# A change to a kernel

A Trainium2 kernel in raw Bass. Each change is traced through the code before it is run; then its result is given, and at the end why.

## The inputs

From the reference program:

~~~python
D_MODEL = 1024
BATCH = 1
SEQ = 512
DEPTH = 2
DEC_BATCH = 8
DEC_SEQ = 8
PAST_LEN = 256
PAGE_SIZE = 128
D_MIX = D_MODEL
D_A = D_MIX // 2
H_A = 8
DH_A = D_A // H_A
CHUNK = 128
D_B = D_MIX - D_A
H_B = 4
DV = D_B // H_B
DK = DV // 2
D_QK = H_B * 2 * DK
D_IN = 2 * D_A + 2 * D_QK + D_B
Q_BLOCK = 128
ATTN_SCALE = DK ** -0.5
NEG_INF = -1e30
N_GROUPS = 4
E_PER = 4
N_EXP = N_GROUPS * E_PER
TOP_K = 2
D_E = 256
EPS = 1e-6
kernel_name = "hymba_chunkmlp_diffattn_hmoe_step"
_drawn_inputs = setup_inputs
def setup_inputs(seed: int = 0) -> dict:
    key = jax.random.key(seed)
    ks = jax.random.split(key, 26)
    n_pages = PAST_LEN // PAGE_SIZE
    n_used = DEC_BATCH * n_pages
    n_pool = n_used + n_used // 4
    f = jnp.float32
    nrm = lambda k, shape, s: jax.random.normal(k, shape, f) * s
    gain = lambda k, shape: 1.0 + 0.02 * jax.random.normal(k, shape, f)
    page_table = jax.random.permutation(ks[4], n_pool)[:n_used].reshape(DEC_BATCH, n_pages).astype(jnp.int32)
    return {
        "x_prompt": nrm(ks[0], (BATCH, SEQ, D_MODEL), 1.0),
        "x_sample": nrm(ks[1], (DEC_BATCH, DEC_SEQ, D_MODEL), 1.0),
        "cache_k": nrm(ks[2], (DEPTH, n_pool, PAGE_SIZE, H_B, 2 * DK), 1.0),
        "cache_v": nrm(ks[3], (DEPTH, n_pool, PAGE_SIZE, H_B, DV), 1.0),
        "page_table": page_table,
        "norm1_g": gain(ks[5], (DEPTH, D_MODEL)),
        "w_in": nrm(ks[6], (DEPTH, D_MODEL, D_IN), D_MODEL ** -0.5),
        "a_vnorm_g": gain(ks[7], (DEPTH, D_A)),
        "a_ws": nrm(ks[8], (DEPTH, H_A, CHUNK, CHUNK), CHUNK ** -0.5),
        "a_bs": 1.0 + nrm(ks[9], (DEPTH, H_A, CHUNK), 0.02),
        "qn_g": gain(ks[10], (DEPTH, DK)),
        "kn_g": gain(ks[11], (DEPTH, DK)),
        "lam_q1": nrm(ks[12], (DEPTH, DK), 0.1),
        "lam_k1": nrm(ks[13], (DEPTH, DK), 0.1),
        "lam_q2": nrm(ks[14], (DEPTH, DK), 0.1),
        "lam_k2": nrm(ks[15], (DEPTH, DK), 0.1),
        "b_onorm_g": gain(ks[16], (DEPTH, DV)),
        "w_out": nrm(ks[17], (DEPTH, D_MIX, D_MODEL), D_MIX ** -0.5),
        "norm2_g": gain(ks[18], (DEPTH, D_MODEL)),
        "router_g": nrm(ks[19], (DEPTH, D_MODEL, N_GROUPS), D_MODEL ** -0.5),
        "router_e": nrm(ks[20], (DEPTH, D_MODEL, N_EXP), D_MODEL ** -0.5),
        "w_gate": nrm(ks[21], (DEPTH, N_EXP, D_MODEL, D_E), D_MODEL ** -0.5),
        "w_up": nrm(ks[22], (DEPTH, N_EXP, D_MODEL, D_E), D_MODEL ** -0.5),
        "w_down": nrm(ks[23], (DEPTH, N_EXP, D_E, D_MODEL), D_E ** -0.5),
    }
def setup_inputs(seed=0):
    import zlib
    import numpy as np
    out = dict(_drawn_inputs(seed))
    spreads = {}
    factors = {'a_vnorm_g': 8.108, 'a_bs': 9.624, 'b_onorm_g': 2.966, 'norm2_g': 4.162}
    for name, (base, spread) in spreads.items():
        noise = np.random.default_rng([zlib.crc32(name.encode()), seed]).standard_normal(out[name].shape)
        drawn = base * np.exp(spread * noise) if base else spread * noise
        out[name] = __import__('jax').numpy.asarray(drawn.astype(out[name].dtype))
    for name, factor in factors.items():
        out[name] = (out[name] * factor).astype(out[name].dtype)
    return out
~~~

## The kernel

This version passes the check below. Parts that the changes do not touch are left out, as marked.

~~~python
import math
from contextlib import ExitStack, contextmanager
import numpy as np
import concourse.bass as bass
from concourse import mybir
ALU = mybir.AluOpType
ACT = mybir.ActivationFunctionType
AX = mybir.AxisListType
F32 = mybir.dt.float32
BF16 = mybir.dt.bfloat16
P = 128
L = 2
D = 1024
KD = D // P
NT = 5
TP = 4
TOK = NT * P
NB, NS = 8, 8
NROW = NB * NS
H = 4
# ... lines 21 to 24 left out
E, G, EG = 16, 4, 4
# ... lines 26 to 29 left out
W = 512
HALF = KD // 2
PIECE = HALF * W
RING = 6
# ... lines 34 to 38 left out
EXTRA = 2 * (TP * P + NROW) // P - 1
# ... lines 40 to 50 left out
NPAR = _at
C_ID, C_CAUSAL, C_BATCH, C_SPREAD, C_FIRST = (slice(i * P, (i + 1) * P) for i in range(5))
NC32 = 8 * P + NT * 4 + 24
C_TRI = slice(5 * P, 7 * P)
C_IOTA = slice(7 * P, 8 * P)
C_ROWS = slice(8 * P, 8 * P + NT * 4)
# ... lines 57 to 59 left out
B_SWAP, B_SWAP_CAUSAL = slice(2 * P, 3 * P), slice(3 * P, 4 * P)
PAIRS = NB // 2
B_SAMPLE = slice(4 * P, 4 * P + PAIRS * NROW)
B_ONES, B_BEFORE, B_FOLD = (slice(4 * P + PAIRS * NROW + i * P, 4 * P + PAIRS * NROW + (i + 1) * P) for i in range(3))
NC16 = 7 * P + PAIRS * NROW
# ... lines 65 to 70 stand in the diff
        self.answers, self.begin = answers, start
        Count.every.append(self)
    def step(self, loop):
        if self.answers:
            return self.answers.step(loop)
# ... lines 76 to 82 stand in the diff
        out = local
        for n in names:
            if self.step(n):
# ... lines 86 to 97 stand in the diff
    after = {c: c.local for c in Count.every}
    with eng.Else():
        for c in before:
# ... lines 101 to 114 stand in the diff
    def others():
        with turns(eng, "extra") as q:
            only_if(eng, n_extra > q * 2 + 2, lambda: pair("x", q * 2 + 2, q), **moved)
# ... lines 118 to 124 stand in the diff
    with eng.Fori(0, TURNS[name]) as i:
        Count.loops.append((name, i, TURNS[name]))
        yield i
        Count.loops.pop()
    for c in Count.every:
        if c in before and c.local != before[c]:
# ... lines 131 to 137 stand in the diff
        def count(name, start=0, answers=None):
            return Count(ctx.enter_context(nc.semaphore(name)), name, totals, start, answers)
        h_rows = nc.dram_tensor("h_rows", [TOK, D], F32).ap()
        y_rows = nc.dram_tensor("y_rows", [2 * TOK, D], F32).ap()
        x = sb("x", [P, NT, D])
        ring = sb("ring", [P, RING, PIECE])
        hT_cols = sb("hT", [P, KD * TOK])
# ... lines 145 to 149 left out
        cat_cols = sb("cat", [P, KD * TOK])
# ... lines 151 to 157 left out
        qk = sb("qk", [P, 2 * H * TOK])
        qT, kT = (qk[:, i * H * TOK:(i + 1) * H * TOK].rearrange("p (h t) -> p h t", h=H) for i in range(2))
        hn2 = qk[:, :].rearrange("p (t n) -> p t n", t=NT)
        par = sb("par", [P, NPAR])
# ... lines 162 to 167 stand in the diff
        oS = sb("oS", [P, W])
        fold = sb("fold", [P, 64])
        c32 = sb("c32", [P, NC32])
        c16 = sb("c16", [P, NC16], BF16)
        st = sb("st", [P, 640])
        lg = sb("lg", [P, NT, 20])
        cmpA = cat_cols[:, 0:NT * NR * EG].rearrange("p (n j) -> p n j", j=EG)
        cmpB = cat_cols[:, 512:512 + NT * NR * EG].rearrange("p (n j) -> p n j", j=EG)
        sil = cat_cols[:, 1024:1536].rearrange("p (b f) -> p b f", b=2)
        act_sb = cat_cols[:, 1536:2048].rearrange("p (b f) -> p b f", b=2)
        actT = cat_cols[:, 2048:2560].rearrange("p (b f t) -> p b f t", b=2, f=2)
# ... lines 179 to 185 stand in the diff
        M = sb("M", [P, NT * E], BF16)
        placed = cat_cols[:, 3840:4240].rearrange("p (i n) -> p i n", i=5)
        gates = cat_cols[:, 4240:4320].rearrange("p (t e) -> p t e", t=NT)
        igat = sb("igat", [P, E + EXTRA + 2], mybir.dt.uint32)
        isca = sb("isca", [P, E + EXTRA], mybir.dt.uint32)
        icur = sb("icur", [P, 2, 2], mybir.dt.uint32)
        flags = sb("flags", [P, 16], mybir.dt.int32)
        half = sb("half", [P, 64])
        pages = sb("pages", [1, NB * PAGES], mybir.dt.int32)
        ps = ctx.enter_context(nc.psum_tensor("ps", [P, 8, 512], F32))
        stat = {}
# ... lines 197 to 206 left out
        full = {u: count(f"full_{u}") for u in FIRST}
        read = {u: count(f"read_{u}", 1, full[u]) for u in FIRST}
        def bank(u, k=0):
            return ps[:, FIRST[u] + k, :]
        landed = [count(f"landed_{s}") for s in range(RING)]
        piece_used = count("piece_used", CREDIT)
        x_in = [count(f"x_in{t}") for t in range(NT)]
        c32_in, c16_in = count("c32_in"), count("c16_in")
        par_in, ws_in = count("par_in"), count("ws_in")
        kc_in, vc_in = ([count(f"{n}_in{b}") for b in range(2)] for n in ("kc", "vc"))
        kc_used, vc_used = count("kc_used", 2), count("vc_used", 2)
        pages_in = count("pages_in")
        k_stored, va_stored, v_stored, stored = count("k_stored"), count("va_stored"), count("v_stored"), count("stored")
        act_s, dve_s, pool_s = count("act_s"), count("dve_s"), count("pool_s")
        dve_c, pool_c = count("dve_c"), count("pool_c")
        pool_passed = ctx.enter_context(nc.semaphore("pool_passed"))
        x_ready = count("x_ready", NT)
        h_stored = count("h_stored")
        hs_in = [count(f"hs_in{b}") for b in range(2)]
        hs_used = [count(f"hs_used{b}", 1) for b in range(2)]
# ... lines 227 to 233 stand in the diff
        GROUPS += [range(E + 4 * i, E + 4 * i + 4) for i in range(EXTRA // 4)]
        EXTRA_AT = {"e": W_LAYER, "x": W_LAYER + 2 * PER_EXPERT}
        INDEX_AT = {0: 2, 1: 3, 2: 4, 5: 5, 7: 6}
        UP_AT = [N_DENSE + max(3 * n - 1, 0) for n in range(E)]
# ... lines 238 to 257 left out
        def extra_slots(eng, name):
            eng.wait_ge(*dve_s.at("flags"))
            eng.sem_inc(passed[name], 1)
            return eng.value_load(flags[0:1, 0:1], min_val=0, max_val=EXTRA)
        @block.sync
# ... lines 263 to 279 stand in the diff
                    sp.dma_start(ring[:, SLOT[i], :], d["w"][bass.DynSlice(l * W_LAYER + PIECE_AT[i], 1), :, :].rearrange("a p n -> (a p) n")
                                 ).then_inc(*landed[SLOT[i]].inc("w", i, by=16))
                n_extra = extra_slots(sp, "sp")
                def load(key, b, number, q):
                    e = sp.value_load(flags[0:1, bass.DynSlice(number + 1, 1)] if key == "x" else flags[0:1, number + 1:number + 2], min_val=0, max_val=E - 1)
                    for j in range(PER_EXPERT):
                        i = EXTRA_AT[key] + b * PER_EXPERT + j
                        sp.wait_ge(piece_used.sem, l * PER_LAYER + q * (2 * PER_EXPERT) + (i - RING + 1 + CREDIT))
                        sp.dma_start(ring[:, SLOT[i], :],
                                     d["w"][bass.DynSlice(l * W_LAYER + e * PER_EXPERT + (N_DENSE + j), 1), :, :].rearrange("a p n -> (a p) n")
                                     ).then_inc(*landed[SLOT[i]].inc("w", i, by=16))
                extras(sp, n_extra, load, arrivals=landed)
            for t in range(NT):
                n = NROW if t == TP else P
                sp.wait_ge(x_ready.sem, L * NT + t + 1)
                sp.dma_start(d["ys"] if t == TP else d["yp"][t * P:(t + 1) * P, :], x[0:n, t, :]).then_inc(*stored.inc(by=16))
            sp.wait_ge(stored.sem, stored.now())
            sp.wait_ge(*v_stored.at("v"))
            sp.wait_ge(*va_stored.at("va"))
            sp.wait_ge(*k_stored.at("k"))
        @block.gpsimd
        def _(pool):
            nc.gpsimd.memset(half[:, :], -0.5).then_inc(*pool_c.inc())
            pool.dma_start(pages[:, :], d["pages"]).then_inc(*pages_in.inc(by=16))
            def wait(sem, value):
# ... lines 305 to 312 stand in the diff
            def cache_load(b, l, buffer, table, arrived, used, view):
                wait(used.sem, l * NB + (b + 1))
                for g in range(PAGES):
                    page = pool.value_load(pages[0:1, b * PAGES + g:b * PAGES + g + 1], min_val=0, max_val=NPOOL - 1)
                    pool.dma_start(buffer(b % 2, g), view(d[table][bass.DynSlice(l * NPOOL + page, 1)])).then_inc(*arrived[b % 2].inc("kv", b, by=16))
            def keys_load(b, l):
# ... lines 319 to 333 stand in the diff
                for t in range(NT):
                    wait(*dve_s.at("ssk", t))
                    rsqrt(stat["rsk"][:, 8 * t:8 * t + 8], stat["ssk"][:, 8 * t:8 * t + 8], 8, DK, ("rsk", t))
                wait(*dve_s.at("k", NT - 1))
                pool.dma_start(d["kp"][bass.DynSlice(l, 1), :, :, :].rearrange("a t p n -> (a p) t n"), kva[:, 0:TP, :]).then_inc(*k_stored.inc(by=16))
                pool.dma_start(d["ks"][bass.DynSlice(l, 1), :, :].rearrange("a p n -> (a p) n"), kva[0:NROW, TP, :]).then_inc(*k_stored.inc("k", by=16))
                for t in (TP - 1, TP):
                    wait(*read[f"S{t % 2}"].at("z", "v", t))
                pool.dma_start(d["vp"][bass.DynSlice(l, 1), :, :, :].rearrange("a t p n -> (a p) t n"), v[:, 0:TP, :]).then_inc(*v_stored.inc(by=16))
                pool.dma_start(d["vs"][bass.DynSlice(l, 1), :, :].rearrange("a p n -> (a p) n"), v[0:NROW, TP, :]).then_inc(*v_stored.inc("v", by=16))
                for t in range(NT):
                    wait(*dve_s.at("ssq", t))
# ... lines 346 to 349 left out
                def gate_root(t):
                    wait(*act_s.at("ssa", t))
                    rsqrt(stat["rsa"][:, t:t + 1], stat["ssa"][:, t:t + 1], 1, W, ("rsa", t))
                def head_root(t):
                    wait(*dve_s.at("sso", t))
# ... lines 355 to 367 left out
                wait(*dve_s.at("va", NT - 1))
                pool.dma_start(d["cvs"][bass.DynSlice(l, 1), :, :].rearrange("a p n -> (a p) n"), kva[0:NROW, TP, :]).then_inc(*va_stored.inc("va", by=16))
# ... lines 370 to 372 left out
                for t in range(NT):
                    wait(*act_s.at("ss2", t))
                    rsqrt(stat["rs"][:, t:t + 1], stat["ss"][:, t:t + 1], 1, D, ("rs2", t))
                def gather(b, index, key, landed):
                    if key[0] in "ex":
                        wait(*hs_used[b].at("tr", *key))
                    else:
                        wait(*hs_used[b].at("tr", *(key if key[0] == "m" else ("m", E - 2 + b)), less=int(key[0] == "m")))
                    pool.indirect_dma_start(hs[:, b, :], None, h_rows, bass.IndirectOffsetOnAxis(index, 0),
# ... lines 382 to 389 stand in the diff
                    gather(m % 2, igat[:, m:m + 1], ("m", m), hs_in[m % 2])
                for m in range(3):
                    gather_main(m)
                for n in range(E):
                    if n + 3 < E:
                        gather_main(n + 3)
                    if n == E - 2:
                        wait(*dve_s.at("flags"))
                        wait(*dve_s.at("idx", len(GROUPS) - 1))
                        n_extra = pool.value_load(flags[0:1, 0:1], min_val=0, max_val=EXTRA)
                    if n >= E - 2:
                        def first_extra():
                            gather(b, igat[:, E + b:E + b + 1], ("x0", b), hs_inx[b])
# ... lines 403 to 408 stand in the diff
                            return table[:, number + E + more:number + E + more + 1]
                        nc.gpsimd.tensor_copy(icur[:, b, c:c + 1], table[:, bass.DynSlice(number + (E + more), 1)]).then_inc(*pool_c.inc())
                        wait(pool_c.sem, pool_c.now())
                        return icur[:, b, c:c + 1]
# ... lines 413 to 418 stand in the diff
        ATT = [(i, h) for i in range(TP) for h in range(H)]
        @block.tensor
        def _(pe):
            pending = []
            def mm(out, lhsT, rhs, start=True, stop=True, inc=None, tr=False, loose=False):
                if tr:
                    ins = pe.transpose(out, lhsT, rhs)
                else:
                    ins = pe.matmul(out, lhsT, rhs, start=start, stop=stop, skip_group_check=loose)
                if inc:
                    ins.then_inc(*inc)
                elif pending:
                    c, label = pending.pop(0)
                    ins.then_inc(*c.inc(*label))
            def claim(u):
                pe.wait_ge(read[u].sem, full[u].now(1))
            def turn_rows(stage, t, ready):
                rows = hn2[:, t, :] if stage == "h2" else hn[:, t % 2, :]
                pe.wait_ge(*ready)
                for hf in range(2):
                    u = f"T{hf}"
                    claim(u)
                    for j in range(HALF):
                        k = hf * HALF + j
                        mm(bank(u)[:, j * P:(j + 1) * P], rows[:, k * P:(k + 1) * P], ident, tr=True,
                           inc=full[u].inc(stage, t, hf) if j == HALF - 1 else None)
# ... lines 445 to 452 stand in the diff
                    for t in range(NT):
                        u = f"S{t % 2}"
                        if c > 0:
                            claim(u)
                        else:
# ... lines 458 to 460 left out
                            for hf in range(2):
                                pe.wait_ge(*read[f"T{hf}"].at("h1", t, hf))
# ... lines 463 to 686 left out
                def down(b, key, i):
# ... lines 688 to 717 left out
                n_extra = extra_slots(pe, "pe")
                def slot(key, b, number, q):
                    i = EXTRA_AT[key] + b * PER_EXPERT
                    pe.reg_add(gathered[b], gathered[b], 16)
                    turn_in(b, (key, b), (hs_inx[b].sem, pe.snap(gathered[b])))
# ... lines 723 to 729 left out
        def _(act):
            def store_rows(t):
                act.wait_ge(*dve_s.at("hn2", t))
                act.dma_start(h_rows[t * P:(t + 1) * P, :], hn2[:, t, :]).then_inc(*h_stored.inc("h", t, by=16))
            scratch = {"ss1": o_sb[:, :, :].rearrange("p a n -> p (a n)"), "ss2": sqj[:, :, :].rearrange("p a n -> p (a n)")}
# ... lines 735 to 744 stand in the diff
                    act.wait_ge(x_ready.sem, l * NT + (t + 1))
                    square("ss1", t)
                for t in range(3):
                    square_first(t)
                def evacuate(name, dst):
                    for t in range(NT):
                        u = f"S{t % 2}"
                        act.wait_ge(*full[u].at("z", name, t))
                        if name in "kq":
# ... lines 754 to 757 left out
                            nc.scalar.activation(sqj[:, t % 2, :], bank(u), ACT.Square).then_inc(*act_s.inc("sq", name, t))
# ... lines 759 to 794 left out
                def probs(n):
# ... lines 796 to 799 left out
                    for m in range(2):
                        c = 2 * (n % 4) + m
                        ins = nc.scalar.activation(e_sb[:, n % 2, m, 0:(i + 1) * P], bank(f"S{n % 2}", m)[:, 0:(i + 1) * P], ACT.Exp,
# ... lines 803 to 814 left out
                def sample_turned(g, u):
                    act.wait_ge(*full[u].at("pT", g))
                    for c in range(2):
                        ins = nc.scalar.copy(aTs[:, c, :, :, c * NS:(c + 1) * NS],
# ... lines 819 to 847 left out
                nc.scalar.activation(lg[:, :, :], lg[:, :, :], ACT.Exp).then_inc(*act_s.inc("lgexp"))
                def silu(b, key):
                    act.wait_ge(*full[f"S{b}"].at("gu", *key))
                    nc.scalar.activation(sil[:, b, :], bank(f"S{b}")[:, 0:DE], ACT.Silu).then_inc(*act_s.inc("sil", *key))
                def act_turned(b, key):
                    act.wait_ge(*full["J"].at("actT", *key))
                    nc.scalar.copy(actT[:, b, :, :], bank("J")[:, 0:2 * P].rearrange("p (f t) -> p f t", f=2)).then_inc(*read["J"].inc("actT", *key))
                def result(b, key, reused):
                    act.wait_ge(*full["O"].at("down", *key))
                    if reused:
                        act.wait_ge(*y_out[b].at("y", "m", E - 2 + b if key[0] in "ex" else key[1] - 2))
                    nc.scalar.copy(y_sb[:, b, :], ps[:, 6:8, :].rearrange("p a n -> p (a n)")).then_inc(*read["O"].inc("down", *key))
# ... lines 860 to 866 left out
                n_extra = extra_slots(act, "act")
                def slot(key, b, number, q):
                    silu(b, (key, b))
                    act_turned(b, (key, b))
                    result(b, (key, b), True)
# ... lines 872 to 888 stand in the diff
            def link(ins):
# ... lines 890 to 901 stand in the diff
                        dve.wait_ge(x_in[t].sem, 16)
                    dve.wait_ge(*pool_c.at(stage_r, t))
                    vec.tensor_scalar(hn2[:, t, :] if stage == "h2" else hn[:, t % 2, :], x[:, t, :], stat["rs"][:, t:t + 1], None, ALU.mult).then_inc(*dve_s.inc("hn" + stage[1], t))
                def turned(t):
                    for hf in range(2):
                        dve.wait_ge(*full[f"T{hf}"].at(stage, t, hf))
                        g = par[:, PAR[gain]][:, hf * HALF:(hf + 1) * HALF].unsqueeze(2).to_broadcast([P, HALF, P])
                        vec.tensor_tensor(hT[:, hf * HALF:(hf + 1) * HALF, t * P:(t + 1) * P],
                                          bank(f"T{hf}").rearrange("p (j t) -> p j t", j=HALF), g, ALU.mult).then_inc(*read[f"T{hf}"].inc(stage, t, hf))
                return scaled, turned
            def norm_rows(stage, stage_r, gain):
                scaled, turned = norm_tile(stage, stage_r, gain)
                for t in range(NT + 1):
                    if t < NT:
                        scaled(t)
                    if t >= 1:
                        turned(t - 1)
            def groups(ap, n, w):
                return ap.rearrange("p (n w) -> p n w", n=n)
            def wide(ap, n, w):
# ... lines 922 to 930 stand in the diff
                for i in range(2):
                    link(vec.tensor_tensor(tmp[:, i * DK:(i + 1) * DK], lam[:, 2 * i * DK:(2 * i + 1) * DK], lam[:, (2 * i + 1) * DK:(2 * i + 2) * DK], ALU.mult))
                vec.tensor_reduce(stat["lam"][:, 0:2], groups(tmp[:, 0:2 * DK], 2, DK), AX.X, ALU.add).then_inc(*dve_s.inc("lamdot"))
                link(vec.memset(hn[:, :, :], 0.0))
                def sums(name, t):
                    dve.wait_ge(*act_s.at("sq", name, t))
                    if name == "q":
                        dve.wait_ge(dve_c.sem, dve_c.now())
                    vec.tensor_reduce(stat["ssk"][:, 8 * t:8 * t + 8], groups(sqj[:, t % 2, :], 8, DK), AX.X, ALU.add).then_inc(*dve_s.inc("ss" + name, t))
                for t in range(NT):
                    sums("k", t)
                for t in range(NT):
                    dve.wait_ge(*pool_c.at("rsk", t))
# ... lines 944 to 946 left out
                    vec.tensor_tensor(z, z, across(par[:, PAR["kn"]], 8, DK), ALU.mult).then_inc(*dve_s.inc("k", t))
                for t in range(NT):
                    sums("q", t)
                for t in range(NT):
                    dve.wait_ge(*pool_c.at("rsq", t))
# ... lines 952 to 957 left out
                def sample_queries():
                    for m in range(2):
                        for c in range(2):
                            r, at = slice(m * DK, (m + 1) * DK), 2 * NS * c + NS * m
                            ins = vec.tensor_copy(qS[r, :, :, at:at + NS].rearrange("p (g c) h t -> p c g h t", c=2)[:, c],
                                                  qT[r, :, TP * P:TP * P + NROW].rearrange("p h (g c t) -> p c g h t", c=2, t=NS)[:, c])
                    ins.then_inc(*dve_s.inc("qS"))
# ... lines 965 to 1017 left out
                        vec.tensor_tensor(groups(o, H, DV), groups(bank("O"), H, DV), wide(stat["r0"][:, 4 * (t % 2):4 * (t % 2) + 4], H, DV), ALU.mult
                                          ).then_inc(*read["O"].inc("o", t))
# ... lines 1020 to 1039 left out
                    vec.tensor_scalar(out, src, par[:, PAR["on"]], par[:, PAR["keep"]], ALU.mult, ALU.mult).then_inc(*read[u].inc("oT", t))
# ... lines 1041 to 1050 left out
                def add_out(n, t):
                    u = f"S{n}"
                    dve.wait_ge(*full[u].at("y", n, t))
                    cols = x[:, t, n * W:(n + 1) * W]
# ... lines 1055 to 1083 left out
                scaled, turned = norm_tile("h2", "rs2", "g2")
# ... lines 1085 to 1095 left out
                dve.wait_ge(*full["O"].at("logits"))
                vec.tensor_copy(lg[:, :, :], bank("O")[:, 0:NT * 20].rearrange("p (t n) -> p t n", t=NT)).then_inc(*read["O"].inc("logits"))
                dve.wait_ge(*read["O"].at("logits"))
# ... lines 1099 to 1102 left out
                cols = lg[:, :, :].rearrange("p t (s j) -> p (t s) j", j=EG)
# ... lines 1104 to 1107 left out
                first = c32[:, C_FIRST][:, 0:EG * EG].rearrange("p (j i) -> p j i", j=EG).unsqueeze(1).to_broadcast([P, sets, EG, EG])
                link(vec.tensor_tensor(B4, B4, first, ALU.mult))
                link(vec.tensor_tensor(A, A, B, ALU.add))
                link(vec.tensor_reduce(stat["rank"], A, AX.X, ALU.add))
                ranks = stat["rank"].rearrange("p (t s j) -> p t s j", t=NT, j=EG)
                link(vec.tensor_scalar(stat["goh"].rearrange("p (t g) -> p t g", t=NT), ranks[:, :, 0, :], 0.5, None, ALU.is_lt))
                ex = stat["ex"].rearrange("p (n j) -> p n j", j=EG)
# ... lines 1115 to 1125 stand in the diff
                vec.scalar_tensor_tensor(R, bank("I")[:, 0:NT * E], 1.0, M[:, :], ALU.add, ALU.mult).then_inc(*read["I"].inc("ranks"))
                dve.wait_ge(*read["I"].at("ranks"))
                iota = c32[:, C_IOTA]
                def one_hot(s, places, label=None):
                    ins = vec.tensor_tensor(onehot[:, s % 4, :, :], places.unsqueeze(2).to_broadcast([P, NT, P]), across(iota, NT, P), ALU.is_equal)
                    if label is not None:
                        ins.then_inc(*dve_s.inc("onehot", label))
                    return ins
                def index(g):
                    dve.wait_ge(*full["I"].at("idx", g))
                    n = len(GROUPS[g])
                    cols = bank("I")[:, 0:4 * n].rearrange("p (s c) -> p s c", c=4)
                    s0 = GROUPS[g][0]
                    link(vec.tensor_reduce(work[:, 0:n], cols[:, :, 0:3], AX.X, ALU.add))
                    vec.scalar_tensor_tensor(work[:, 4:4 + n], cols[:, :, 3], float(TOK), work[:, 0:n], ALU.mult, ALU.add).then_inc(*read["I"].inc("idx", g))
                    dve.wait_ge(*read["I"].at("idx", g))
                    vec.tensor_scalar(igat[:, s0:s0 + n], work[:, 0:n], SKIP, None, ALU.add)
                    vec.tensor_scalar(isca[:, s0:s0 + n], work[:, 4:4 + n], SKIP, None, ALU.add).then_inc(*dve_s.inc("idx", g))
# ... lines 1144 to 1162 left out
                def logits_down():
                    link(vec.tensor_copy(stat["ex"].rearrange("p (t n) -> p t n", t=NT), lg[:, :, G:NR]))
                    link(vec.tensor_reduce(stat["gm"], lgg, AX.X, ALU.max))
                    link(vec.tensor_tensor(lgg, lgg, wide(stat["gm"], NT, G), ALU.subtract))
                    link(vec.tensor_reduce(stat["em"], ex, AX.X, ALU.max))
                    link(vec.tensor_tensor(ex, ex, wide(stat["em"], NT * G, EG), ALU.subtract))
# ... lines 1169 to 1174 stand in the diff
                    link(vec.tensor_tensor(stat["ex"], stat["ex"], M[:, :], ALU.mult))
                    link(vec.tensor_reduce(stat["es"], ex, AX.X, ALU.add))
                    link(vec.scalar_tensor_tensor(stat["es"], stat["goh"], -1.0, stat["es"], ALU.mult, ALU.add))
                    link(vec.tensor_scalar(stat["es"], stat["es"], 1.0, 1e-30, ALU.add, ALU.max))
                    link(vec.reciprocal(stat["em"], stat["es"]))
# ... lines 1180 to 1185 left out
                        link(vec.tensor_reduce(stat["gAB"][:, a * NT:(a + 1) * NT], work.rearrange("p (t e) -> p t e", t=NT), AX.X, ALU.add))
                def extra_plan():
# ... lines 1188 to 1206 left out
                    vec.tensor_copy(flags[:, 1:1 + EXTRA], work[:, 0:EXTRA]).then_inc(*dve_s.inc("flags"))
# ... lines 1208 to 1218 left out
                def gated(b, key):
                    dve.wait_ge(*act_s.at("sil", *key))
# ... lines 1221 to 1234 left out
                        in_turned((n + 1) % 2, ("m", n + 1))
                    gated(n % 2, ("m", n))
                n_extra = extra_slots(dve, "dve")
                def slot(key, b, number, q):
# ... lines 1239 to 1254 stand in the diff
def layout(a):
    f = np.float32
    def blocks(w):
        k, n = w.shape
# ... lines 1259 to 1261 left out
    for l in range(L):
        parts = w[l * W_LAYER:(l + 1) * W_LAYER]
        cols = blocks(w_in[l])
# ... lines 1265 to 1271 left out
    par = np.zeros((L, P, NPAR), f)
# ... lines 1273 to 1278 left out
    for l in range(L):
        init = 0.8 - 0.6 * math.exp(-0.3 * l)
# ... lines 1281 to 1289 left out
    c32 = np.zeros((P, NC32), f)
# ... lines 1291 to 1300 left out
    rows = np.zeros((P, NT, 4))
# ... lines 1302 to 1307 left out
    c16 = np.zeros((P, NC16), f)
# ... lines 1309 to 1315 left out
    row, key = np.arange(32), np.arange(64)
# ... lines 1317 to 1330 left out
    for n, shape in _SHAPES:
# ... lines 1332 to 1338 left out
    for _ in range(2):
# ... lines 1340 to 1346 left out
~~~

## The check

Each version is built for the chip and then run in the instruction-level simulator with its race detector on. The run must end, and the outputs must be finite and agree with the reference within bounds. A version can fail by a data race, a semaphore race, a deadlock, NaN or inf, wrong values, a read of memory that it has not written, or a refusal by the build. The simulator fills memory that was never written with NaN and refuses most reads of bytes that still belong to an earlier tile. The race detector takes semaphore waits and drains, with what follows from them, as order. Queue order serves between TensorE's matmuls and transposes, except in the row-tile case below; on another engine it does not order a compute instruction's write after an earlier compute instruction's read, whatever the distance. It also counts as data races, when nothing orders them, two engines on one PSUM bank and 32-partition quadrant, reads included; two matmuls from different row tiles of one tiling mode into one bank and quadrant; and two Pool instructions in which different Q7 cores both read or both write the same 16 partitions, the cores being counted from each operand's start partition. A wait on an engine's compute instruction covers its earlier compute instructions. Most reads of SBUF or PSUM bytes last written under another tensor's name are refused, padding included.

## Change 1, to the kernel above

~~~diff
--- before.py
+++ after.py
@@ -65,6 +65,7 @@
 class Count:
     loops = []
     every = []
+    layer = 0
     def __init__(self, sem, name, totals, start=0, answers=None):
         self.sem, self.name, self.totals = sem, name, totals
         self.local, self.where = start, totals.setdefault(("where", name), {})
@@ -76,7 +77,7 @@
         return self.totals.get((self.name, loop), 0)
     def inc(self, *label, by=1):
         self.local += by
-        self.where[label] = (self.local, tuple(n for n, _, _ in Count.loops))
+        self.where[(Count.layer, *label)] = (self.local, tuple(n for n, _, _ in Count.loops))
         return self.sem, by
     def value(self, local, names):
         active = {n: i for n, i, _ in Count.loops}
@@ -86,12 +87,16 @@
                 out = (active[n] if n in active else TURNS[n] - 1) * self.step(n) + out
         return out
     def at(self, *label, less=0):
-        local, names = (self.answers or self).where.get(label, (1 + less, ()))
+        local, names = (self.answers or self).where.get((Count.layer, *label), (1 + less, ()))
         return self.sem, self.value(local - less + (self.begin if self.answers else 0), names)
     def now(self, more=0):
         return self.value(self.local + more, [n for n, _, _ in Count.loops])
-TURNS = {"layer": L, "extra": EXTRA // 2 - 1}
-def only_if(eng, cond, body, arrivals=(), uncounted=()):
+TURNS = {"extra": EXTRA // 2 - 1}
+def layers():
+    for l in range(L):
+        Count.layer = l
+        yield l
+def only_if(eng, cond, body, arrivals=(), uncounted=(), otherwise=None):
     before = {c: c.local for c in Count.every}
     with eng.If(cond):
         body()
@@ -101,14 +106,16 @@
             c.local = before[c]
         if not arrivals:
             eng.drain()
+        if otherwise:
+            otherwise()
         for c in before:
-            if after[c] != before[c] and c not in uncounted:
+            if after[c] != c.local and c not in uncounted:
                 if c in arrivals:
                     eng.wait_ge(c.sem, c.now())
-                eng.sem_inc(c.sem, after[c] - before[c])
+                eng.sem_inc(c.sem, after[c] - c.local)
                 c.local = after[c]
     eng.nop()
-def extras(eng, n_extra, slot, **moved):
+def extras(eng, n_extra, slot, done=None, otherwise=None, **moved):
     def pair(key, number, q):
         slot(key, 0, number, q)
         only_if(eng, n_extra > number + 1, lambda: slot(key, 1, number + 1, q), **moved)
@@ -118,7 +125,9 @@
     def first():
         pair("e", 0, 0)
         only_if(eng, n_extra > 2, others, **moved)
-    only_if(eng, n_extra > 0, first, **moved)
+        if done:
+            done()
+    only_if(eng, n_extra > 0, first, otherwise=otherwise, **moved)
 @contextmanager
 def turns(eng, name):
     before = {c: c.local for c in Count.every}
@@ -131,7 +140,7 @@
             c.totals[(c.name, name)] = c.local - before[c]
             c.local = before[c] + TURNS[name] * (c.local - before[c])
 def program(nc, totals, d):
-    Count.loops, Count.every = [], []
+    Count.loops, Count.every, Count.layer = [], [], 0
     with ExitStack() as ctx:
         def sb(name, shape, dt=F32):
             return ctx.enter_context(nc.sbuf_tensor(name, shape, dt))
@@ -162,6 +171,7 @@
         ws = sb("ws", [P, HA, P])
         kc = sb("kc", [P, 2, H, PAGES * P])
         vc = sb("vc", [P, 2, PAGES, W])
+        blank = vc[:, 0, :, :].rearrange("p g n -> p (g n)")
         sqj = sb("sqj", [P, 2, W])
         tmp = sb("tmp", [P, W])
         o_sb = sb("o_sb", [P, 2, W])
@@ -179,7 +189,7 @@
         onehot = cat_cols[:, 2560:3840].bitcast(BF16).rearrange("p (b t s) -> p b t s", b=4, t=NT)
         hs = hT_cols[:, 0:2 * D].rearrange("p (b n) -> p b n", b=2)
         hsT = hT_cols[:, 2 * D:4 * D].rearrange("p (b k t) -> p b k t", b=2, k=KD)
-        both = [cols[:, b * 2 * D:(b + 1) * 2 * D].rearrange("p (a n) -> p a n", a=2) for cols in (hT_cols, qk) for b in range(2)]
+        y_low, y_high = (cols[:, :].rearrange("p (t n) -> p t n", t=NT) for cols in (qk, cat_cols))
         y_sb = hn
         rows_of = sb("rows_of", [P, NT, E, 4], BF16)
         rows_ofx = sb("rows_ofx", [P, EXTRA, NT, 4], BF16)
@@ -227,7 +237,8 @@
         y_out = [count(f"y_out{b}") for b in range(2)]
         hs_inx = [count(f"hs_inx{b}") for b in range(2)]
         y_outx = [count(f"y_outx{b}") for b in range(2)]
-        y_in = [count(f"y_in{b}") for b in range(4)]
+        early_in, low_in, high_in = ([count(f"{n}_in{t}") for t in range(NT)] for n in ("early", "low", "high"))
+        id_in, blank_out = count("id_in"), count("blank_out")
         passed = {e: ctx.enter_context(nc.semaphore(f"passed_{e}")) for e in ("sp", "act", "dve", "pe")}
         block = ctx.enter_context(nc.Block())
         GROUPS = [range(0, 2), range(2, 4), range(4, 8), range(8, 12), range(12, 16)]
@@ -263,17 +274,23 @@
         def _(sp):
             for c in [*read.values(), piece_used, kc_used, vc_used, x_ready, *hs_used]:
                 sp.sem_inc(c.sem, c.begin)
-            for t in range(NT):
+            def x_load(t):
                 n = NROW if t == TP else P
                 sp.dma_start(x[0:n, t, :], d["xs"] if t == TP else d["xp"][t * P:(t + 1) * P, :]).then_inc(*x_in[t].inc(by=16))
-                if t == 0:
-                    sp.dma_start(c32[:, :], d["c32"]).then_inc(*c32_in.inc(by=16))
-                    sp.dma_start(cat_cols[:, 0:NC16], d["c16"]).then_inc(*c16_in.inc(by=16))
-            with turns(sp, "layer") as l:
+            x_load(0)
+            sp.dma_start(c32[:, C_ID], d["c32"][:, C_ID]).then_inc(*id_in.inc(by=16))
+            for l in layers():
                 for i in range(W_LAYER):
                     sp.wait_ge(piece_used.sem, l * PER_LAYER + (before_it(i) + 1 + CREDIT))
-                    if i == 0:
-                        sp.wait_ge(x_ready.sem, l * NT + 2)
+                    if i == 2 and l == 0:
+                        for t in range(1, NT):
+                            x_load(t)
+                        sp.dma_start(c32[:, P:NC32], d["c32"][:, P:NC32]).then_inc(*c32_in.inc(by=16))
+                        sp.dma_start(cat_cols[:, 0:NC16], d["c16"]).then_inc(*c16_in.inc(by=16))
+                    elif i == 2:
+                        Count.layer = l - 1
+                        sp.wait_ge(*high_in[TP].at("high"))
+                        Count.layer = l
                     if i == N_DENSE:
                         sp.wait_ge(*full["O"].at("o", TP - 1))
                         sp.wait_ge(*full[SO_AT[3]].at("so", 3))
@@ -305,8 +322,7 @@
                 pool.wait_ge(sem, value)
                 pool.sem_inc(pool_passed, 1)
             def rsqrt(dst, src, n, size, label):
-                if Count.loops:
-                    wait(pool_c.sem, pool_c.now())
+                wait(pool_c.sem, pool_c.now())
                 nc.gpsimd.tensor_scalar(stat["ms"][:, 0:n], src, 1.0 / size, EPS, ALU.mult, ALU.add).then_inc(*pool_c.inc())
                 wait(pool_c.sem, pool_c.now())
                 nc.gpsimd.tensor_tensor(dst, stat["ms"][:, 0:n], half[:, 0:n], ALU.pow).then_inc(*pool_c.inc(*label))
@@ -319,15 +335,23 @@
                 cache_load(b, l, lambda c, g: kc[:, c, :, g * P:(g + 1) * P], "ck", kc_in, kc_used, lambda a: a.rearrange("a p h t -> (a p) h t"))
             def values_load(b, l):
                 cache_load(b, l, lambda c, g: vc[:, c, g, :], "cv", vc_in, vc_used, lambda a: a.rearrange("a p n -> (a p) n"))
-            with turns(pool, "layer") as l:
-                wait(read["J"].sem, l * full["J"].step("layer") + 1)
+            for l in layers():
+                if l:
+                    Count.layer = l - 1
+                    wait(*read["J"].at("actT", "x", 1))
+                    Count.layer = l
                 pool.dma_start(par[:, :], d["par"][bass.DynSlice(l, 1), :, :].rearrange("a p n -> (a p) n")).then_inc(*par_in.inc("par", by=16))
                 for t in range(NT):
                     wait(*act_s.at("ss1", t))
                     rsqrt(stat["rs"][:, t:t + 1], stat["ss"][:, t:t + 1], 1, D, ("rs1", t))
                     if t == 2:
                         pool.dma_start(ws[:, :, :], d["ws"][bass.DynSlice(l, 1), :, :, :].rearrange("a p h t -> (a p) h t")).then_inc(*ws_in.inc("ws", by=16))
-                wait(pages_in.sem, 16)
+                if l == 0:
+                    wait(*dve_s.at("blank"))
+                    for t in range(NT):
+                        pool.dma_start(y_rows[TOK + t * P:TOK + (t + 1) * P, :], blank).then_inc(*blank_out.inc(by=16))
+                    wait(pages_in.sem, 16)
+                    wait(blank_out.sem, blank_out.now())
                 for b in range(2):
                     keys_load(b, l)
                     values_load(b, l)
@@ -382,8 +406,9 @@
                                             bounds_check=TOK - 1, oob_is_err=False).then_inc(*landed.inc("hs", *key, by=16))
                 def scatter(b, index, key, landed):
                     wait(*read["O"].at("down", *key))
-                    pool.indirect_dma_start(y_rows, bass.IndirectOffsetOnAxis(index, 0), y_sb[:, b, :], None,
-                                            bounds_check=2 * TOK - 1, oob_is_err=False).then_inc(*landed.inc("y", *key, by=16))
+                    rows = y_rows[0:TOK, :] if key == ("m", E - 1) else y_rows
+                    pool.indirect_dma_start(rows, bass.IndirectOffsetOnAxis(index, 0), y_sb[:, b, :], None,
+                                            bounds_check=rows.shape[0] - 1, oob_is_err=False).then_inc(*landed.inc("y", *key, by=16))
                 wait(*h_stored.at("h", NT - 1))
                 def gather_main(m):
                     wait(*dve_s.at("idx", min(g for g, es in enumerate(GROUPS) if m in es)))
@@ -403,6 +428,12 @@
                         b = n - (E - 2)
                         only_if(pool, n_extra > b, first_extra, uncounted=hs_inx)
                     scatter(n % 2, isca[:, n:n + 1], ("m", n), y_out[n % 2])
+                    if n == E - 2:
+                        for b in range(2):
+                            wait(*y_out[b].at("y", "m", E - 2 - b))
+                        for t in range(NT):
+                            pool.dma_start(y_low[0:NROW if t == TP else P, t, :], y_rows[TOK + t * P:TOK + t * P + (NROW if t == TP else P), :]
+                                           ).then_inc(*early_in[t].inc("early", by=16))
                 def move(key, b, number, q):
                     def rows_at(table, more, c):
                         if key == "e":
@@ -413,6 +444,9 @@
                     def next_in():
                         gather(b, rows_at(igat, 2, 0), (key, b), hs_inx[b])
                     wait(*read["O"].at("down", key, b))
+                    if (key, b) == ("e", 0):
+                        for t in range(NT):
+                            wait(*early_in[t].at("early"))
                     scatter(b, rows_at(isca, 0, 1), (key, b), y_outx[b])
                     only_if(pool, n_extra > number + 2, next_in, uncounted=hs_inx)
                 extras(pool, n_extra, move, uncounted=[*hs_inx, *y_outx])
@@ -445,8 +479,8 @@
             gathered = [pe.alloc_register(f"gathered{b}") for b in range(2)]
             for reg in gathered:
                 pe.reg_mov(reg, 0)
-            pe.wait_ge(c32_in.sem, 16)
-            with turns(pe, "layer"):
+            pe.wait_ge(id_in.sem, 16)
+            for l in layers():
                 def arrived(i):
                     pe.wait_ge(*landed[SLOT[i]].at("w", i))
                 def rows(name, c):
@@ -735,10 +769,12 @@
             scattered = [act.alloc_register(f"scattered{b}") for b in range(2)]
             for reg in scattered:
                 act.reg_mov(reg, 0)
-            with turns(act, "layer") as l:
+            act.wait_ge(pool_c.sem, 1)
+            for l in layers():
+                nc.scalar.activation(scratch["ss1"][:, 0:1], half[:, 0:1], ACT.Square).then_inc(*act_s.inc("table"))
                 def square(stage, t):
-                    if t:
-                        act.wait_ge(*act_s.at(stage, t - 1))
+                    if t or stage == "ss1":
+                        act.wait_ge(act_s.sem, act_s.now())
                     nc.scalar.activation(scratch[stage], x[:, t, :], ACT.Square, accum_out=stat["ss"][:, t:t + 1]).then_inc(*act_s.inc(stage, t))
                 def square_first(t):
                     act.wait_ge(x_in[t].sem, 16)
@@ -872,17 +908,27 @@
                     act.reg_add(scattered[b], scattered[b], 16)
                     act.wait_ge(y_outx[b].sem, act.snap(scattered[b]))
                     act.sem_inc(passed["act"], 1)
-                extras(act, n_extra, slot)
-                for t in range(NT):
+                def high_load(t):
                     n = NROW if t == TP else P
-                    if t == 0:
-                        act.wait_ge(*full["O"].at("down", "x", 1))
-                        for b in range(2):
-                            act.wait_ge(*y_out[b].at("y", "m", E - 2 + b))
-                    if t == TP:
-                        act.wait_ge(x_ready.sem, l * NT + (NT + t - 3))
-                    for a in range(2):
-                        act.dma_start(both[t % 4][0:n, a, :], y_rows[a * TOK + t * P:a * TOK + t * P + n, :]).then_inc(*y_in[t % 4].inc("y", t, by=16))
+                    act.dma_start(y_high[0:n, t, :], y_rows[t * P:t * P + n, :]).then_inc(*high_in[t].inc("high", by=16))
+                def scattered_mains():
+                    for b in range(2):
+                        act.wait_ge(*y_out[b].at("y", "m", E - 2 + b))
+                    act.wait_ge(*full["O"].at("down", "x", 1))
+                def load_again():
+                    scattered_mains()
+                    for t in range(NT + 2):
+                        if t < NT:
+                            n = NROW if t == TP else P
+                            act.wait_ge(*early_in[t].at("early"))
+                            act.dma_start(y_low[0:n, t, :], y_rows[TOK + t * P:TOK + t * P + n, :]).then_inc(*low_in[t].inc("low", by=16))
+                        if t >= 2:
+                            high_load(t - 2)
+                def load_high():
+                    scattered_mains()
+                    for t in range(NT):
+                        high_load(t)
+                extras(act, n_extra, slot, done=load_again, otherwise=load_high)
         @block.vector
         def _(dve):
             vec = nc.vector
@@ -890,12 +936,14 @@
                 ins.then_inc(*dve_c.inc())
                 dve.wait_ge(dve_c.sem, dve_c.now())
             vec.memset(x[NROW:P, TP, :], 0.0)
-            dve.wait_ge(c32_in.sem, 16)
-            dve.wait_ge(c16_in.sem, 16)
-            vec.tensor_copy(c16[:, :], cat_cols[:, 0:NC16]).then_inc(*dve_s.inc("init"))
-            rows = c32[:, C_ROWS].rearrange("p (t c) -> p t c", c=4)
-            vec.tensor_copy(rows_of[:, :, :, :], rows.unsqueeze(2).to_broadcast([P, NT, E, 4]))
-            vec.tensor_copy(rows_ofx[:, :, :, :], rows.unsqueeze(1).to_broadcast([P, EXTRA, NT, 4]))
+            vec.memset(blank, 0.0).then_inc(*dve_s.inc("blank"))
+            def constants():
+                dve.wait_ge(c32_in.sem, 16)
+                dve.wait_ge(c16_in.sem, 16)
+                vec.tensor_copy(c16[:, :], cat_cols[:, 0:NC16]).then_inc(*dve_s.inc("init"))
+                rows = c32[:, C_ROWS].rearrange("p (t c) -> p t c", c=4)
+                vec.tensor_copy(rows_of[:, :, :, :], rows.unsqueeze(2).to_broadcast([P, NT, E, 4]))
+                vec.tensor_copy(rows_ofx[:, :, :, :], rows.unsqueeze(1).to_broadcast([P, EXTRA, NT, 4]))
             def norm_tile(stage, stage_r, gain):
                 def scaled(t):
                     if stage == "h1":
@@ -922,9 +970,11 @@
                 return ap.unsqueeze(2).to_broadcast([P, n, w])
             def across(ap, n, w):
                 return ap.unsqueeze(1).to_broadcast([P, n, w])
-            with turns(dve, "layer"):
-                dve.wait_ge(*par_in.at("par"))
-                norm_rows("h1", "rs1", "g1")
+            for l in layers():
+                if l == 0:
+                    dve.wait_ge(*par_in.at("par"))
+                    norm_rows("h1", "rs1", "g1")
+                    constants()
                 dve.wait_ge(*ws_in.at("ws"))
                 vec.tensor_tensor(ws[:, :, :], ws[:, :, :], across(c32[:, C_CAUSAL], HA, P), ALU.mult).then_inc(*dve_s.inc("ws"))
                 lam = par[:, PAR["lam"]]
@@ -1115,11 +1165,16 @@
                 flat = placed[:, :, :]
                 selA, selB, R, win, work = (flat[:, i, :] for i in range(5))
                 goh4 = wide(stat["goh"], NT * G, EG)
-                for sel, op, c in ((selA, ALU.is_lt, 0.5), (selB, ALU.is_equal, 1.0)):
-                    link(vec.scalar_tensor_tensor(sel.rearrange("p (t g j) -> p t g j", t=NT, j=EG), ranks[:, :, 1:1 + G, :], c,
-                                                  goh4.rearrange("p (t g) j -> p t g j", t=NT), op, ALU.mult))
-                link(vec.memset(placed[NROW:P, 0:2, TP * E:NT * E], 0.0))
-                vec.tensor_tensor(M[:, :], selA, selB, ALU.add).then_inc(*dve_s.inc("M"))
+                link(vec.scalar_tensor_tensor(selA.rearrange("p (t g j) -> p t g j", t=NT, j=EG), ranks[:, :, 1:1 + G, :], 1.5,
+                                              goh4.rearrange("p (t g) j -> p t g j", t=NT), ALU.is_lt, ALU.mult))
+                link(vec.memset(placed[NROW:P, 0, TP * E:NT * E], 0.0))
+                vec.tensor_copy(M[:, :], selA).then_inc(*dve_s.inc("M"))
+                one, other = groups(selA, NT * G, EG), groups(win, NT * G, EG)
+                vec.memset(other[:, :, 3:4], 0.0)
+                vec.tensor_copy(other[:, :, 2:3], one[:, :, 3:4])
+                link(vec.tensor_tensor(other[:, :, 1:2], one[:, :, 2:3], one[:, :, 3:4], ALU.add))
+                link(vec.tensor_tensor(other[:, :, 0:1], one[:, :, 1:2], other[:, :, 1:2], ALU.add))
+                link(vec.tensor_tensor(selB, selA, win, ALU.mult))
                 vec.tensor_copy(rows_of[:, :, :, 3], selB.rearrange("p (t e) -> p t e", t=NT))
                 dve.wait_ge(*full["I"].at("ranks"))
                 vec.tensor_copy(stat["cnt"], bank("I")[:, NT * E:(NT + 1) * E])
@@ -1169,6 +1224,7 @@
                     vec.tensor_copy(lg[:, :, G:20], stat["ex"].rearrange("p (t n) -> p t n", t=NT)).then_inc(*dve_s.inc("lgsub"))
                 def gate_values():
                     dve.wait_ge(*act_s.at("lgexp"))
+                    link(vec.tensor_tensor(selA, selA, selB, ALU.subtract))
                     link(vec.tensor_reduce(stat["gs"], lgg, AX.X, ALU.add))
                     link(vec.reciprocal(stat["gw"], stat["gs"]))
                     link(vec.tensor_copy(stat["ex"].rearrange("p (t n) -> p t n", t=NT), lg[:, :, G:20]))
@@ -1239,16 +1295,30 @@
                     in_turned(b, (key, b))
                     gated(b, (key, b))
                 extras(dve, n_extra, slot)
-                for t in range(NT):
+                def add_rows(t, a, rows, arrival):
                     n = NROW if t == TP else P
-                    dve.wait_ge(*y_in[t % 4].at("y", t))
-                    for a in range(2):
-                        ins = vec.scalar_tensor_tensor(x[0:n, t, :], both[t % 4][0:n, a, :], stat["gAB"][0:n, a * NT + t:a * NT + t + 1],
-                                                       x[0:n, t, :], ALU.mult, ALU.add)
-                        if a:
-                            ins.then_inc(*x_ready.inc())
-                        else:
-                            link(ins)
+                    dve.wait_ge(*arrival)
+                    return vec.scalar_tensor_tensor(x[0:n, t, :], rows[0:n, t, :], stat["gAB"][0:n, a * NT + t:a * NT + t + 1], x[0:n, t, :], ALU.mult, ALU.add)
+                def add_low(t):
+                    dve.wait_ge(*early_in[t].at("early"))
+                    link(add_rows(t, 1, y_low, low_in[t].at("low")))
+                def add_high(t):
+                    add_rows(t, 0, y_high, high_in[t].at("high")).then_inc(*x_ready.inc())
+                scaled, turned = norm_tile("h1", "rs1", "g1")
+                for t in range(NT + 4):
+                    if t < NT:
+                        add_low(t)
+                    if 2 <= t < NT + 2:
+                        add_high(t - 2)
+                    if l + 1 < L:
+                        Count.layer = l + 1
+                        if 3 <= t < NT + 3:
+                            scaled(t - 3)
+                        if t == 4:
+                            dve.wait_ge(*par_in.at("par"))
+                        if t >= 4:
+                            turned(t - 4)
+                        Count.layer = l
         return totals
 _SHAPES = [("yp", (4 * P, D)), ("ys", (NROW, D)), ("kp", (L, TP, P, W)), ("vp", (L, TP, P, W)), ("ks", (L, NROW, W)),
            ("vs", (L, NROW, W)), ("cvs", (L, NROW, W))]
~~~

### Trace

1. Hunks in order.
- `Count.layer` joins every label; `turns("layer")` becomes the Python generator `layers()`.
- `only_if` and `extras` gain `otherwise` and `done`.
- `blank` is a view of `vc[:, 0]`. `both` becomes `y_low` (qk) and `y_high` (cat_cols). `y_in` becomes `early_in`, `low_in`, `high_in`; `id_in` and `blank_out` are new.
- SP: x tile 0 and the identity load first; the rest loads at `i == 2`. In layer 1, `i == 2` waits on `high_in`.
- Pool: `rsqrt` always waits; upper `y_rows` is blanked; scatter 15 is narrowed; early loads are added.
- PE waits on `id_in`. ACT gains a "table" activation and `load_again`/`load_high`.
- DVE: `constants()` moves, selA/selB change meaning, and the adds interleave with the next layer's norm.

2. Labels and layers. `Count.layer` stays 1 once an engine body ends. So on DVE, `dve_s.inc("blank")` outside the loop records `(1, "blank")`, while Pool looks up `(0, "blank")`. Is the wait wrong? The fallback is `(1 + less, ())`, value 1. The preceding `vec.memset(x[NROW:P, TP, :], 0.0)` has no increment, so blank is the first dve_s increment and reaches exactly 1. The miss yields the right number. "init" is recorded inside layer 0. SP's final `v_stored.at("v")` is looked up with layer 1 and gets the last value. Pool's and SP's cross-layer waits set `Count.layer = l - 1` and restore it.

3. `only_if` with `otherwise`, on ACT. If branch: `load_again` adds 16 to each `low_in` and `high_in`. Else: locals are reset, `load_high` adds 16 to each `high_in`, so `after[c] != c.local` holds for `low_in` but not for `high_in`; `low_in` gets `sem_inc` 16. Layer 0 ends at 16, layer 1 at 32 on either branch. The branches exclude each other, so no wait sees two sources.
Does Else deadlock? It waits for the main scatters and `full["O"].at("down", "x", 1)`. PE's Else raises full O after a drain and waits for nothing that ACT raises after `load_high`. No cycle.

4. Blank rows. `vc[:, 0]` is PAGES*W = 2*512 = 1024 wide, equal to D. Five DMAs cover rows 640 to 1279. Pool waits for `blank_out` at 80 before `values_load(0, l)` overwrites vc and long before any scatter. An early read of rows not yet scattered in layer 0 therefore gives zero, not NaN.

5. Routing. selA becomes rank below 1.5, both winners. M is its copy, with sample padding cleared first. For j = 0..3, `other` holds the count of winners after j: other3 = 0, other2 = one3, other1 = one2 + one3, other0 = one1 + other1. With winners 1 and 3: other1 = 1 and other3 = 0, so selB = {1}. After `selA - selB`, selA = {3}. Each token keeps one entry of each kind. The unlinked memset and copy precede linked instructions whose dve_c waits cover them before selB reads `win`. `rows_of[..., 3]` takes selB, so +TOK and `gAB` column a = 1 agree. Some of the lines between "M" and `gate_values` are left out; whether one needs disjoint selA there is not visible.

6. Can expert 15 write the upper half? Its j is 3, so selB is always 0 and its valid indices are below TOK. Empty slots carry SKIP and are dropped by `bounds_check`, now 639. The slice starts at row 0, so offsets stay the same.

7. Early loads. At n = 14 Pool waits y_out[0] for m14 and y_out[1] for m13: all scatters 0 to 14. Scatter 15 names only `y_rows[0:TOK]`, disjoint from the read. The first extra scatter that may hit the upper half waits all five `early_in`. The destination qk held hn2; `h_stored` covers its DMA readers, and the DVE chain to the indices follows the PE transposes.
With extras, ACT waits `early_in` before reloading each y_low tile, after its slots waited `y_outx`. DVE waits both early and low before reading. Without extras, every second-half row came from experts 0 to 14.

8. y_high lies over sil, act_sb, actT, onehot and placed. It is 5*1024 = 5120 columns, and KD*TOK = 5120. ACT issues only after full O for the last slot, or PE's drained Else. PE has then read the last actT, which follows DVE's last `gated`. If `gate_values` precedes that `gated`, placed is free too; its call site is left out.

9. Does `scaled` overwrite a y_sb still being scattered, given `y_sb = hn`? The first layer-1 `scaled(0)` is at t = 3. `add_high(0)` at t = 2 waited `high_in[0]`, and ACT issued that DMA after both `y_out` waits and, with extras, after each `y_outx`. Ordered.

10. Tail loop by hand, layer 0.
- t = 0, 1: low 0, 1.
- t = 2: low 2, high 0.
- t = 3: low 3, high 1, scaled 0.
- t = 4: low 4, high 2, scaled 1, par wait, turned 0.
- t = 6: high 4, scaled 3, turned 2.
- t = 8: turned 4.

scaled(s) needs Pool's rs1 s, hence ACT's square s and x_ready 5 + s + 1. High s runs one iteration before scaled s. scaled(s) comes after turned(s-2), so the hn half is free. The relative order scaled(s), turned(s-1) is that of `norm_rows`, so an ACT square placed within evacuations still finds its turned tiles. Pool reaches rs1 after read J, which ACT raises before or at its Else. No cycle.
PE's layer-1 z for tile 0 needs turned 0, which follows low 4, so qk may then be reused.

11. SP: pieces 0 and 1, then x tiles 1 to 4, all without a condition beyond the initial credit. In layer 1, piece 2 waits for the last high load, which needs only layer-0 weights. x_ready starts at NT, reaches 10, then 15; final waits are 11 to 15.

12. Late constants. PE starts with the identity alone; `id_in` covers it. Later readers wait on DVE results after `constants()`, as far as printed. cat_cols staging is read before attention outputs are due; those writers are partly left out. DVE's mask multiply of ws follows `c32_in`.

13. ACT "table": reads half, written by Pool and covered by `pool_c` at 1; writes scratch in o_sb, whose attention users precede "flags". Square 0 then waits `act_s.now()`, covering the overlapping write. `rsqrt`'s wait at first is also 1, met by the half memset.
Unrolling doubles the code and the `value_load` calls; the Trainium skill does not say what a register budget allows.

14. Weighing. No printed line gives a race, cycle or wrong number. The riskiest new access is the early read of upper `y_rows` while scatter 15 runs, closed by `rows = y_rows[0:TOK, :] if key == ("m", E - 1) else y_rows` and other3 = 0. Next is the reuse of cat_cols for y_high, closed by the full O wait. What remains is hidden users of selA, cat or c16. The forecast is a pass.

Verdict before the run: it passes the check (chance of passing: 75 in 100).

### Result

The version passed the check. It also gave the right result on a Trainium2 chip.

## Why change 1 passed

A near version failed with a data race:

~~~text
RaceCondition: Single-core race (core 0)
WRITE(y_rows) without proper synchronization with prior op READ(y_rows) that updates early_in3 to 16, but this WRITE only waited on early_in3 >= 0. Both are SDMA packets (numbered per (queue, engine) ring, over the whole run, in the order their producers registered them): prior is packets on SWDGE queue 0 (qPoolDynamic) engines 0,1,2,3,4,5,6,7,8,9,10,11,12,13,14,15 (#80 on engine 0); current is packet #84 on SWDGE queue 0 (qPoolDynamic) engine 0: one is a single packet on engine 0 and the other is sprayed over several engines, of which that one is not known to move, alone, the bytes both touch [cut]
[cut]
~~~

From that version to this one:

~~~diff
--- before.py
+++ after.py
@@ -350,5 +350,5 @@
                     wait(*dve_s.at("blank"))
                     for t in range(NT):
-                        pool.dma_start(y_rows[t * P:(t + 1) * P, :], blank).then_inc(*blank_out.inc(by=16))
+                        pool.dma_start(y_rows[TOK + t * P:TOK + (t + 1) * P, :], blank).then_inc(*blank_out.inc(by=16))
                     wait(pages_in.sem, 16)
                     wait(blank_out.sem, blank_out.now())
@@ -407,6 +407,7 @@
                 def scatter(b, index, key, landed):
                     wait(*read["O"].at("down", *key))
-                    pool.indirect_dma_start(y_rows, bass.IndirectOffsetOnAxis(index, 0), y_sb[:, b, :], None,
-                                            bounds_check=2 * TOK - 1, oob_is_err=False).then_inc(*landed.inc("y", *key, by=16))
+                    rows = y_rows[0:TOK, :] if key == ("m", E - 1) else y_rows
+                    pool.indirect_dma_start(rows, bass.IndirectOffsetOnAxis(index, 0), y_sb[:, b, :], None,
+                                            bounds_check=rows.shape[0] - 1, oob_is_err=False).then_inc(*landed.inc("y", *key, by=16))
                 wait(*h_stored.at("h", NT - 1))
                 def gather_main(m):
@@ -432,5 +433,5 @@
                             wait(*y_out[b].at("y", "m", E - 2 - b))
                         for t in range(NT):
-                            pool.dma_start(y_low[0:NROW if t == TP else P, t, :], y_rows[t * P:t * P + (NROW if t == TP else P), :]
+                            pool.dma_start(y_low[0:NROW if t == TP else P, t, :], y_rows[TOK + t * P:TOK + t * P + (NROW if t == TP else P), :]
                                            ).then_inc(*early_in[t].inc("early", by=16))
                 def move(key, b, number, q):
@@ -444,4 +445,7 @@
                         gather(b, rows_at(igat, 2, 0), (key, b), hs_inx[b])
                     wait(*read["O"].at("down", key, b))
+                    if (key, b) == ("e", 0):
+                        for t in range(NT):
+                            wait(*early_in[t].at("early"))
                     scatter(b, rows_at(isca, 0, 1), (key, b), y_outx[b])
                     only_if(pool, n_extra > number + 2, next_in, uncounted=hs_inx)
@@ -907,5 +911,5 @@
                 def high_load(t):
                     n = NROW if t == TP else P
-                    act.dma_start(y_high[0:n, t, :], y_rows[TOK + t * P:TOK + t * P + n, :]).then_inc(*high_in[t].inc("high", by=16))
+                    act.dma_start(y_high[0:n, t, :], y_rows[t * P:t * P + n, :]).then_inc(*high_in[t].inc("high", by=16))
                 def scattered_mains():
                     for b in range(2):
@@ -918,5 +922,5 @@
                             n = NROW if t == TP else P
                             act.wait_ge(*early_in[t].at("early"))
-                            act.dma_start(y_low[0:n, t, :], y_rows[t * P:t * P + n, :]).then_inc(*low_in[t].inc("low", by=16))
+                            act.dma_start(y_low[0:n, t, :], y_rows[TOK + t * P:TOK + t * P + n, :]).then_inc(*low_in[t].inc("low", by=16))
                         if t >= 2:
                             high_load(t - 2)
@@ -1167,8 +1171,8 @@
                 vec.tensor_copy(M[:, :], selA).then_inc(*dve_s.inc("M"))
                 one, other = groups(selA, NT * G, EG), groups(win, NT * G, EG)
-                vec.memset(other[:, :, 0:1], 0.0)
-                vec.tensor_copy(other[:, :, 1:2], one[:, :, 0:1])
-                link(vec.tensor_tensor(other[:, :, 2:3], one[:, :, 0:1], one[:, :, 1:2], ALU.add))
-                link(vec.tensor_tensor(other[:, :, 3:4], other[:, :, 2:3], one[:, :, 2:3], ALU.add))
+                vec.memset(other[:, :, 3:4], 0.0)
+                vec.tensor_copy(other[:, :, 2:3], one[:, :, 3:4])
+                link(vec.tensor_tensor(other[:, :, 1:2], one[:, :, 2:3], one[:, :, 3:4], ALU.add))
+                link(vec.tensor_tensor(other[:, :, 0:1], one[:, :, 1:2], other[:, :, 1:2], ALU.add))
                 link(vec.tensor_tensor(selB, selA, win, ALU.mult))
                 vec.tensor_copy(rows_of[:, :, :, 3], selB.rearrange("p (t e) -> p t e", t=NT))
@@ -1298,7 +1302,7 @@
                 def add_low(t):
                     dve.wait_ge(*early_in[t].at("early"))
-                    link(add_rows(t, 0, y_low, low_in[t].at("low")))
+                    link(add_rows(t, 1, y_low, low_in[t].at("low")))
                 def add_high(t):
-                    add_rows(t, 1, y_high, high_in[t].at("high")).then_inc(*x_ready.inc())
+                    add_rows(t, 0, y_high, high_in[t].at("high")).then_inc(*x_ready.inc())
                 scaled, turned = norm_tile("h1", "rs1", "g1")
                 for t in range(NT + 4):
~~~

The weakest place is the Pool read of half of `y_rows` issued at `n == E - 2`, while the scatter of expert 15 and the extra scatters are still to be issued. The near version read rows 0 to 575 early. Its first extra scatter had no wait on `early_in`. The message shows this: a `y_rows` write that waited only for `early_in3 >= 0` after a read that takes `early_in3` to 16. It does not name the scatter; the first extra one is likely.

This version reads rows 640 to 1215 early and closes the path of the first extra scatter. `rows = y_rows[0:TOK, :] if key == ("m", E - 1) else y_rows` makes scatter 15 disjoint from the read. Values allow this because `vec.memset(other[:, :, 3:4], 0.0)` makes selB zero for the last expert of each group, so expert 15 has no upper row. `wait(*early_in[t].at("early"))` for all five tiles precedes the first extra scatter. The blanking, the loads and the gate halves are swapped to match.

The trace in hindsight. The forecast was right. Steps 6 and 7 decided it: expert 15 is confined to rows 0 to 639, the early read covers 640 to 1215, and the first extra scatter waits for all five early loads. Recounted: y_out waits for experts 14 and 13, x_ready 10 then 15, final waits 11 to 15, widths 5120. Step 6 took the effect of SKIP from an unprinted value. Steps 5, 8, 10, 12 and 13 rested partly on left-out lines: users of disjoint selA, the call site of `gate_values`, ACT's placement of squares, cat_cols writers, and the o_sb users. The pass settles these doubts for the checked inputs, as well as the build question about unrolling.

To carry over. When a DMA read of a DRAM buffer is moved ahead of later indirect scatters into it, check for each later scatter that it cannot write the read rows (here by a declared slice that excludes them, with the routing values keeping to that slice) or that it is ordered behind the read (here by a wait on the read's completion semaphore).
